# A change to a kernel

A Trainium2 kernel in raw Bass. Each change is traced through the code before it is run; then its result is given, and at the end why.

## The inputs

From the reference program:

~~~python
D_MODEL = 1024
BATCH = 1
SEQ = 256
DEPTH = 1
HEAD_DIM = 64
MIX_WIDTH = D_MODEL
RWKV_WIDTH = MIX_WIDTH // 2
MOBA_WIDTH = MIX_WIDTH - RWKV_WIDTH
RWKV_HEADS = RWKV_WIDTH // HEAD_DIM
MOBA_HEADS = MOBA_WIDTH // HEAD_DIM
DECAY_LORA = max(32, int(round(1.8 * D_MODEL ** 0.5 / 32)) * 32)
AAA_LORA = max(32, int(round(1.8 * D_MODEL ** 0.5 / 32)) * 32)
GATE_LORA = max(32, int(round(0.6 * D_MODEL ** 0.8 / 32)) * 32)
RWKV_LN_EPS = 64e-5
RWKV_PROJ = 3 * RWKV_WIDTH + DECAY_LORA + AAA_LORA + GATE_LORA
MOBA_PROJ = 3 * MOBA_WIDTH
IN_COLS = RWKV_PROJ + MOBA_PROJ
MOBA_BLOCK = 256
MOBA_TOPK = 3
MOBA_QUERY_CHUNK = 16
N_EXPERTS = 32
TOP_K = 4
D_FF = D_MODEL
SWIGLU_LIMIT = 7.0
SWIGLU_ALPHA = 1.702
EXPERT_ROWS = 128
NORM_EPS = 1e-6
N_MIXERS = 2
N_MEM = 256
MEM_HEADS = 4
MEM_HD = 64
SB_HEADS = 12
SB_HD = 64
SB_BLOCK = 128
HG_HEADS = 6
HG_DK = 128
HG_DV = 128
HG_CHUNK = 64
D_FF_2 = 4 * D_MODEL
D_MIX = SB_HEADS * SB_HD + MEM_HEADS * MEM_HD
LN_EPS = 1e-5
def setup_inputs(seed=0):
    out = dict(first_inputs(seed))
    for name, value in second_inputs(seed + 1).items():
        if name != "x":
            out[name + "_2"] = value
    return out
def setup_inputs(seed=0):
    import zlib
    import numpy as np
    out = dict(_drawn_inputs(seed))
    spreads = {}
    factors = {'norm1_g': 3.438,
     'rwkv_w_up': 8.0,
     'rwkv_k_k': 25.269,
     'rwkv_k_a': 3.539,
     'rwkv_ln_g': 18.589,
     'rwkv_ln_b': 45.591,
     'q_norm_g': 8.0,
     'k_norm_g': 8.0,
     'b_router': 30.878,
     'b_gate_up': 62.231,
     'b_down': 64.0,
     'ln_ffn_b_2': 2.782,
     'norm2_g': 4.894}
    for name, (base, spread) in spreads.items():
        noise = np.random.default_rng([zlib.crc32(name.encode()), seed]).standard_normal(out[name].shape)
        drawn = base * np.exp(spread * noise) if base else spread * noise
        out[name] = __import__('jax').numpy.asarray(drawn.astype(out[name].dtype))
    for name, factor in factors.items():
        out[name] = (out[name] * factor).astype(out[name].dtype)
    return out
~~~

## The kernel

This version passes the check below. Parts that the changes do not touch are left out, as marked.

~~~python
from contextlib import ExitStack
import math
import numpy as np
import concourse.bass as bass
from concourse import mybir
F32 = mybir.dt.float32
I32 = mybir.dt.int32
ALU = mybir.AluOpType
ACT = mybir.ActivationFunctionType
AX = mybir.AxisListType
P = 128
D = 1024
T = 256
KT = D // P
TT = T // P
HD = 64
RW = 512
RT = RW // P
LOW, GLOW = 64, 160
LORA = 2 * LOW + GLOW
E_N = 32
FF = 1024
SB_W = 768
FF2 = 4096
BIG = -1.0e30
EXP_HALF = math.exp(-0.5)
ATT_SCALE = HD ** -0.5
ALPHA = 2.0 ** 0.25
# ... lines 29 to 35 stand in the diff
CHUNKS_E = 6
N_MOE = E_N * CHUNKS_E
TOP_K = 4
N_ITEM = E_N + (T * TOP_K - 1) // CAP + 1
N_PRO = 22
LEVELS = [1, 2, 4, 8, 16, 32, 64]
ROW = {}
_r = 0
for _name, _n in [("b_ada", 48), ("c", 8), ("norm1_g", 8), ("norm2_g", 8), ("mu", 15), ("w0", 4), ("a0", 4),
                  ("k_k", 4), ("k_a", 4), ("r_k", 4), ("ln_g", 4), ("ln_b", 4), ("qn", 1), ("kn", 1)]:
    ROW[_name] = _r
    _r += _n
N_ROWS = _r
ROW2 = {"lnm_g": N_ROWS, "lnm_b": N_ROWS + 8, "lnf_g": N_ROWS + 16, "lnf_b": N_ROWS + 24}
N_ROWS2 = 32
N_FIRST = ROW["norm2_g"]
MILESTONES = {
    "tensor": [
        "par_turned", "xss", "mod_turned", "par2_turned", "lora_w", "lora_a", "lora_g", "kkss", "bonss", "qkss", "vturned",
        "biki_turned", "shift_0", "shift_1", "wsh_spread", "logits", "ranks",
    ],
    "scalar": [
        "sigc_ready", "h_ready", "tanh_ready", "gate_sig", "sg_ready", "a_ready", "kksq",
        "g_copied", "kk_norm", "decays", "fac_ready", "qk_rs", "vtok_ready", "biki_tok",
        "shift_out", "prob_e", "p1_copied",
    ],
    "vector": [
        "eps_ready", "xsq_d", "silc_ready", "mods_ready", "kk_raw", "q_ready", "fac_arg",
        "kk_ready", "rk_ready", "biki_ready", "qk_inv", "bonus_ready", "cen_ready", "y_ready",
        "shift_ready", "wsh_ready", "zeroed", "lbias_out", "neg_max", "sel_mask", "wt_ready", "npass_ready",
        "up_s0", "x_sums", "up_s1", "hid_s0", "up_s2", "hid_s1", "up_s3", "hid_s2", "up_s4", "hid_s3", "up_s5", "hid_s4",
        "up_s6", "hid_s5", "down_t0", "hid_s6", "down_t1", "hid_s7",
        "down_t2", "down_t3", "down_t4", "down_t5", "down_t6", "down_t7",
    ],
}
class Chain:
    def __init__(self, eng, sem):
        self.eng, self.sem, self.n = eng, sem, 0
    def add(self, ins):
        self.n += 1
        ins.then_inc(self.sem, 1)
    def wait(self):
        self.eng.wait_ge(self.sem, self.n)
    def link(self, ins):
        self.add(ins)
        self.wait()
def build(nc, a, out):
    ctx = ExitStack()
    with ctx:
        def sb(name, shape, dt=F32):
            return ctx.enter_context(nc.sbuf_tensor(name, shape, dt))
        sems = {}
        def S(name):
            if name not in sems:
                sems[name] = ctx.enter_context(nc.semaphore(name))
            return sems[name]
        passed = {e: 0 for e in MILESTONES}
        def mark(name):
            e = next(e for e in MILESTONES if name in MILESTONES[e])
            assert MILESTONES[e][passed[e]] == name, (e, name)
            passed[e] += 1
            return S(f"{e}_milestones"), 1
        def at(name):
            e = next(e for e in MILESTONES if name in MILESTONES[e])
            return S(f"{e}_milestones"), MILESTONES[e].index(name) + 1
        ring = sb("ring", [P, RING, SLOT])
        ident = sb("ident", [P, P])
        ones = sb("ones", [P, P])
        pos_tri = sb("pos_tri", [P, P])
        iota = sb("iota", [P, T])
        neg_tri = sb("neg_tri", [P, P])
        neg_ones = sb("neg_ones", [P, P])
        km = sb("km", [P, 2, T])
        vmem = sb("vmem", [P, 2, T])
        sb_neg = sb("sb_neg", [P, 3 * P])
        strip = sb("strip", [P, 62])
        par = sb("par", [P, N_ROWS + N_ROWS2])
        b_rout = sb("b_rout", [1, E_N])
        w_rout = sb("w_rout", [P, KT, E_N])
        id4 = sb("id4", [P, E_N])
# ... lines 116 to 141 left out
        hT = ring[:, 8, 0:KT * T].rearrange("p (k t) -> p k t", k=KT)
# ... lines 143 to 147 left out
        ws = ring[:, 4:8, :].rearrange("p a b -> p (a b)")
# ... lines 149 to 156 left out
        late = ring[:, 9, :]
# ... lines 158 to 193 left out
        sc_p = [view(work_f, 0, [2, 3 * P]), view(ring[:, 8, :], 0, [2, 3 * P])]
# ... lines 195 to 216 left out
        mod_acc = ([ring[:, 8, KT * T + 512 * i:KT * T + 512 * (i + 1)] for i in range(4)]
                   + [sb("mod_acc4", [P, 512])[:, :]]
                   + [ring[:, 8, 512 * i:512 * (i + 1)] for i in range(3)])
        x2sq = view(work_f, 1024, [KT, T])
        shift_d = view(work_f, 5384, [KT, P])
        act = view(work_f, 2048, [4, 2, CAP])
        act_tm = view(work_f, 2560, [512])
        xe = view(work_f, 3072, [4, 2, CAP])
        ended = view(work_f, 1024, [N_ITEM, E_N])[0:1, :, :]
        x_tm = mod_acc[4]
        ye = view(work_f, 3584, [512])
        sel = view(work_f, 4096, [TT, CAP])
        selw = view(work_f, 4224, [TT, 2, CAP])
        selT = view(work_f, 4480, [T])
        gt = view(work_f, 4736, [512])
        ut = view(work_f, 5248, [512])
        sgm = view(work_f, 5760, [512])
        one_e = view(work_f, 6272, [CAP])
        bgu = sb("bgu", [P, 512])[:, :]
        mem_tok = view(ws, 9984, [TT, D])
        memT = view(tok_f, 0, [KT, T])
        ws2 = ring[:, 3:7, :].rearrange("p a b -> p (a b)")
        sbq = view(ws2, 0, [6, T])
        sbk = view(ws2, 1536, [6, T])
        sbv = view(ws2, 3072, [TT, SB_W])
        qm = view(ws2, 4608, [2, T])
        ms = view(ws2, 5120, [4, T])
        mpt = view(ws2, 6144, [4, T])
        ee = [view(ws2, 7168 + 1024 * i, [2, 512]) for i in range(2)]
        sp = [view(ws2, 9216 + 1024 * i, [2, 512]) for i in range(2)]
        ln_rows = [view(ws2, 11264 + 1024 * j, [D]) for j in range(4)]
        hid = view(ws2, 0, [32, T])
        fr = view(ws2, 8192, [2, 2, T])
        dd = [view(work_f, 1024 * i, [2, 512]) for i in range(6)]
        hid_p = hid.rearrange("p (q a) t -> p q a t", a=2)
        s2m, s3m, s4m = [view(work_f, 2048 * j, [16, P]) for j in range(3)]
        spare = ring[:, 2, :]
        t_odd = [view(ws2, c0, [2, 512]) for c0 in (9216, 10240, 15360)]
        t_even = [view(spare, 1024 * j, [2, 512]) for j in range(3)]
        z_sums = [view(ws2, c0, [2, 512]) for c0 in (9216, 10240, 15360)]
        x_sums = [view(late, 1024 * j, [2, 512]) for j in range(3)]
        y_sums = [view(spare, 1024 * j, [2, 512]) for j in range(3)]
        wino = [z_sums, x_sums, y_sums]
        up_sums = [[v.rearrange("p a b -> p (a b)").rearrange("p (k n) -> p k n", k=4) for v in g]
                   for g in (y_sums, x_sums)]
        u_p1, u_2, u_3, u_4 = [view(spare, 3072 + 256 * j, [2, P]) for j in range(4)]
        x_t1, x_t2 = [view(late, 3072 + 512 * j, [4, P]) for j in range(2)]
        x_t3 = mod_acc[4].rearrange("p (k n) -> p k n", k=4)
        x_t4 = bgu.rearrange("p (k n) -> p k n", k=4)
        U_BANK = {1: (3, 0), 6: (0, 0), 2: (0, 1), 7: (1, 0), 5: (1, 1), 3: (2, 0), 4: (2, 1)}
        def up_part(i, pr):
            b, h = U_BANK[pr]
            return B((0 if i % 2 else 4) + b).rearrange("p (h q t) -> p h q t", h=2, q=2)[:, h, :, :]
        p1_out = view(ws2, 8192, [512])
        u2, u4 = view(spare, 3072, [512]), view(spare, 3584, [512])
        P_BANK = {1: 0, 6: 1, 5: 2, 2: 3, 3: 4, 7: 5, 4: 6}
        x3t = tok[:, :, :]
        def bank2(i):
            return B(i).rearrange("p (a b) -> p a b", a=2)
        def by_four(v):
            return v.rearrange("p (c q) -> p q c", c=4)
        def chunk_cols(w, c0, n):
            return w[:, c0:c0 + n].rearrange("(k p) n -> p k n", p=P)
        W_IN = [(1536, LORA), (512, 512), (0, 512), (1024, 512), (1824, 512), (2336, 512), (2848, 512)]
        MOBA_SMALL = [16, 52]
        PRO = ([("ada", i) for i in range(4)] + [("in", 0), ("in", 1)]
               + [v for i in range(5) for v in (("ada", 4 + i), ("in", 2 + i))]
               + [("mem", 0), ("ada", 9), ("out", 0), ("out", 1), ("ada", 10), ("ada", 11)])
        assert len(PRO) == N_PRO
        def pos(kind, i):
            return PRO.index((kind, i))
        def on_dve(n):
            return PRO[n][0] == "ada" and PRO[n][1] >= 4
        def halves_before(n):
            return 2 * sum(not on_dve(x) for x in range(n))
        def ada_rows(s):
            return ring[:, s, :].rearrange("p (k n) -> p k n", k=2)
        def pro_slot(n):
            return (n + 2) % PRO_RING
        def slot8(s, n=512):
            return ring[:, s, 0:KT * n].rearrange("p (k n) -> p k n", k=KT)
        def moe_slot(m):
# ... lines 299 to 306 stand in the diff
            return sum(len(W_SB[x]) if x < len(W_SB) else 1 for x in range(n % 4, n + 1, 4))
        block = ctx.enter_context(nc.Block())
        @block.sync
        def _(sp_):
            def load(dst, src, sem):
                nc.sync.dma_start(dst, src).then_inc(sem, 16)
            def pro_freed(n):
                if on_dve(n):
                    sp_.wait_ge(S("mod_acc"), PRO[n][1] - 3)
                else:
                    sp_.wait_ge(S("halves_used"), halves_before(n + 1))
            load(tok[:, :, :], a["x"][0].rearrange("(i p) d -> p i d", p=P), S("x_in"))
            for n in range(N_PRO):
                if n >= PRO_RING:
                    pro_freed(n - PRO_RING)
                s = pro_slot(n)
                kind, i = PRO[n]
                if n == 4:
                    load(mem_tok, a["mem_2"][0].rearrange("(i p) d -> p i d", p=P), S("mem_in"))
                if kind == "ada" and i < 4:
                    load(ada_rows(s), a["w_ada"][0, 2 * P * i:2 * P * (i + 1), 0:2048].rearrange("(k p) n -> p k n", p=P),
                         S(f"pro_in{s}"))
                elif kind == "ada":
                    load(slot8(s), chunk_cols(a["w_ada"][0], 512 * i, 512), S(f"pro_in{s}"))
                elif kind == "in":
                    c0, w = W_IN[i]
                    load(slot8(s, w), chunk_cols(a["w_in"][0], c0, w), S(f"pro_in{s}"))
                elif kind == "mem":
                    load(slot8(s), chunk_cols(a["w_mem_kv_2"][0], 0, 512), S(f"pro_in{s}"))
                else:
                    load(slot8(s), chunk_cols(a["w_out"][0], 512 * i, 512), S(f"pro_in{s}"))
                if n == 5:
                    load(wl[0:LOW, 0, :], a["rwkv_w_up"][0], S("wl_in"))
                    load(wl[LOW:P, 0, :], a["rwkv_a_up"][0], S("wl_in"))
                    load(wl[:, 1, :], a["rwkv_g_up"][0, 0:P, :], S("wl_in"))
                    load(wl[0:GLOW - P, 2, :], a["rwkv_g_up"][0, P:GLOW, :], S("wl_in"))
                if n == 9:
                    load(w_rout[:, :, :], a["w_router"][0].rearrange("(k p) n -> p k n", p=P), S("rout_in"))
                    load(b_rout[:, :], a["b_router"], S("rout_in"))
                    for q in range(4):
                        load(bgu[E_N * q:E_N * (q + 1), :], a["b_gate_up"][0, :, 512 * q:512 * (q + 1)], S("bias_in"))
            def moe_src(e, j):
                if j < 4:
                    h, c0 = j // 2, 2 * (j % 2)
                    return a["w_gate_up"][0, e, 512 * h:512 * (h + 1), :].rearrange(
                        "(p c) n -> p c n", c=4)[:, c0:c0 + 2, :]
                return a["w_down"][0, e, 512 * (j - 4):512 * (j - 3), :].rearrange("(p c) n -> p c n", c=4)
            def moe_src_dyn(e, j):
# ... lines 355 to 365 stand in the diff
                if s < 4:
                    pro_freed(N_PRO - PRO_RING + s)
                elif s < 8:
                    sp_.wait_ge(*at("y_ready"))
# ... lines 370 to 376 stand in the diff
                    sp_.wait_ge(S("e_gu"), g * 5 + [1, 2, 3, 5][j])
                else:
                    sp_.wait_ge(S("e_down"), g * 2 + (j - 3))
# ... lines 380 to 400 stand in the diff
                s = post_slot(n)
                if n < 4:
                    m = max(m for m in range(N_MOE) if moe_slot(m) == s)
                    freed(m % CHUNKS_E, g if m // CHUNKS_E == E_N - 1 else g_early)
                elif n < 9:
                    sp_.wait_ge(S("lin_done"), [2, 5, 6, 8, 10][n - 4])
                elif n < 11:
                    sp_.wait_ge(S("mix_done"), n - 6)
                elif n < 19:
                    sp_.wait_ge(S("up_done"), 2 * (n - 10))
                else:
                    sp_.wait_ge(S("down_used"), 2 * (n - 18))
                if n < 5:
                    c = 0
                    for c0, w in W_SB[n]:
                        load(slot8(s)[:, :, c:c + w], chunk_cols(a["w_in_sb_2"][0], c0, w), S(f"moe_in{s}"))
                        c += w
                elif n < 7:
                    load(slot8(s), chunk_cols(a["w_out_2"][0], 512 * (n - 5), 512), S(f"moe_in{s}"))
                elif n < 15:
                    load(slot8(s), chunk_cols(a["w_up_2"][0], 512 * (n - 7), 512), S(f"moe_in{s}"))
                else:
                    r0 = 512 * (n - 15)
                    load(ring[:, s, :].rearrange("p (k n) -> p k n", k=4),
                         a["w_down_2"][0, r0:r0 + 512, :].rearrange("(k p) n -> p k n", p=P), S(f"moe_in{s}"))
            for i in range(TT):
                for h in range(2):
                    sp_.wait_ge(S("out_ready"), 2 * i + h + 1)
                    nc.sync.dma_start(out[0, i * P:(i + 1) * P, 512 * h:512 * (h + 1)],
                                      tok[:, i, 512 * h:512 * (h + 1)]).then_inc(S("out_stored"), 16)
            sp_.wait_ge(S("out_stored"), 16 * 4)
        @block.gpsimd
        def _(g):
            ch = Chain(g, S("pool_chain"))
            g_ = nc.gpsimd
            g_.memset(prow3, 0.0).then_inc(S("pool_stage"), 1)
            ch.link(g_.memset(ident[:, :], 0.0))
            ch.link(g_.affine_select(out=ident[:, :], in_=ident[:, :], pattern=[[-1, P]], base=0, channel_multiplier=1,
                                     compare_op=ALU.not_equal, fill=1.0))
            ch.link(g_.memset(ones[:, :], 1.0))
            for b in range(2):
                ch.link(g_.memset(praw[b][:, :, 0:1], 0.0))
            g.sem_inc(S("pool_stage"), 1)
            ch.link(g_.memset(blk[:, :], 0.0))
            ch.link(g_.memset(id4[:, :], 0.0))
            ch.link(g_.memset(pos_tri[:, :], 1.0))
            ch.link(g_.memset(lvl, 0.0))
            ch.link(g_.memset(lvl0n, 0.0))
            ch.link(g_.memset(mask_b[:, 0:P], 1.0))
            ch.link(g_.memset(mask_b[:, P:2 * P], -1.0))
            ch.link(g_.memset(mask_k[:, :], 1.0))
            ch.link(g_.memset(neg_tri[:, :], -1.0))
            ch.link(g_.memset(neg_ones[:, :], -1.0))
            ch.link(g_.memset(sb_neg[:, :], 0.0))
            ch.wait()
            def select(v, pattern, base, mult, op, fill=0.0):
                ch.link(g_.affine_select(out=v, in_=v, pattern=pattern, base=base, channel_multiplier=mult,
                                        compare_op=op, fill=fill))
            for q in range(4):
                select(id4[:, :], [[-1, E_N]], -E_N * q, 1, ALU.not_equal, 1.0)
            ch.link(g_.memset(blk[0:HD, 0:HD], 1.0))
            ch.link(g_.memset(blk[HD:P, HD:P], 1.0))
            select(pos_tri[:, :], [[1, P]], 0, -1, ALU.is_gt)
            for m in (mask_b, mask_k):
                select(m[:, 0:P], [[1, P]], 0, -1, ALU.is_gt)
                select(m[:, P:2 * P], [[1, P]], 0, -1, ALU.is_ge)
            select(neg_tri[:, :], [[-1, P]], 0, 1, ALU.is_ge)
            select(sb_neg[:, 0:T], [[1, T]], 0, -1, ALU.is_gt, BIG)
            select(sb_neg[:, T:3 * P], [[1, P]], 0, -1, ALU.is_gt, BIG)
            ch.link(g_.iota(iota[:, :], pattern=[[1, T]], base=0, channel_multiplier=0,
                           allow_small_or_imprecise_dtypes=True))
            ch.link(g_.iota(alibi[:, 0:P], pattern=[[1, P]], base=0, channel_multiplier=-1,
                           allow_small_or_imprecise_dtypes=True))
            ch.link(g_.iota(alibi[:, P:3 * P], pattern=[[1, T]], base=-P, channel_multiplier=-1,
                           allow_small_or_imprecise_dtypes=True))
            for n, b in enumerate(LEVELS):
                v = lvl[:, n, :].rearrange("p (j x) -> p j x", x=2 * b)[:, :, b:2 * b]
                ch.link(g_.memset(v, -1.0 if n == 0 else 1.0))
            ch.link(g_.memset(lvl0n.rearrange("p (j x) -> p j x", x=2)[:, :, 0:1], -1.0))
            ch.wait()
# ... lines 481 to 514 left out
        def _(pe):
# ... lines 516 to 532 left out
            def arrived(n):
                pe.wait_ge(S(f"pro_in{pro_slot(n)}"), 16 * (sum(pro_slot(x) == pro_slot(n) for x in range(n + 1))))
# ... lines 535 to 568 left out
            def proj(n, job):
# ... lines 570 to 572 left out
                for half in range(2):
# ... lines 574 to 578 left out
                    for jj in range(2):
                        j = 2 * half + jj
                        m = min(P, w0 - j * P)
                        if m <= 0:
                            continue
# ... lines 584 to 948 left out
                        last = mm(B(0)[CAP * h:CAP * (h + 1), :], sel[:, ti, :],
                                  tok[:, ti, 512 * h:512 * (h + 1)], start=ti == 0, stop=ti == TT - 1)
                last.then_inc(S("e_gather"), 1)
            def turn_x(g):
                pe.wait_ge(S("e_xtm"), g)
                for c in range(4):
                    last = tr(B(0)[:, c * P:(c + 1) * P], x_tm[:, c * P:(c + 1) * P])
                last.then_inc(S("e_xturn"), 1)
            def scatter():
                for c in range(4):
                    for h in range(2):
                        m = 4 * h + c
                        last = mm(bank2(4 + m // 2)[:, m % 2, :], ye[CAP * h:CAP * (h + 1), c * P:(c + 1) * P],
                                  selT[CAP * h:CAP * (h + 1), :], start=False, stop=False,
                                  skip_group_check=True)
                return last
            pe.wait_ge(S("h2tok_d"), 4)
            gather(1)
            zero(4)
            pe.wait_ge(*at("npass_ready"))
            zero(5)
            turn_x(1)
            pe.wait_ge(S("bias_in"), 16 * 5)
            pg = pe.alloc_register("pe_pg")
            pe.reg_mov(pg, 0)
            def expert(pieces, landed, passes):
                slots = [moe_slot(m) for m in pieces]
                n = pe.value_load(passes, min_val=1, max_val=T // CAP)
                with pe.Fori(0, n):
                    g = pe.snap(pg)
                    pe.reg_add(pg, pg, 1)
                    pe.wait_ge(S("e_one"), g + 1)
                    pe.wait_ge(S("e_xe"), g + 1)
                    pe.wait_ge(S("e_selT"), g + 1)
                    for u in range(2):
                        for h in range(2):
                            r0 = E_N * (2 * u + h)
                            mm(B(1 + u)[CAP * h:CAP * (h + 1), :], one_e[r0:r0 + E_N, :], bgu[r0:r0 + E_N, :],
                               start=True, stop=False)
                    def gate_up(k, u):
                        w = ring[:, slots[k // 2], :].rearrange("p (k n) -> p k n", k=2)
                        for h in range(2):
                            c0 = FF * u + 512 * h
                            ins = mm(B(1 + u)[CAP * h:CAP * (h + 1), :], xe[:, k % 4, k // 4, :],
                                     w[:, k % 2, c0:c0 + 512], start=False, stop=k == KT - 1)
                        return ins
                    for c in range(3):
                        landed(c)
                        for k in (2 * c, 2 * c + 1):
                            for u in range(2):
                                last = gate_up(k, u)
                        last.then_inc(S("e_gu"), 1)
                    landed(3)
                    for u in range(2):
                        for k in (6, 7):
                            last = gate_up(k, u)
                        last.then_inc(S("e_gu"), 1)
                    gather(g + 2)
                    pe.wait_ge(S("e_ye"), g + 1)
                    scatter()
                    pe.wait_ge(S("e_act"), g + 1)
                    for c in range(4):
                        last = tr(B(3)[:, c * P:(c + 1) * P], act_tm[:, c * P:(c + 1) * P])
                    last.then_inc(S("e_actturn"), 1)
                    pe.wait_ge(S("e_selw"), g + 1)
                    for ti in range(TT):
                        last = tr(B(1)[:, ti * P:(ti + 1) * P], selw[:, ti, :, :].rearrange("p a b -> p (a b)"))
                    last.then_inc(S("e_selturn"), 1)
                    turn_x(g + 2)
                    pe.wait_ge(S("e_actT"), g + 1)
                    for h in range(2):
                        mm(B(3)[CAP * h:CAP * (h + 1), :], one_e[0:E_N, :], b_down[:, 512 * h:512 * (h + 1)],
                           start=True, stop=False)
                    for k in range(KT):
                        if k % 4 == 0:
                            landed(4 + k // 4)
                        w = ring[:, slots[4 + k // 4], :].rearrange("p (k n) -> p k n", k=4)
                        for h in range(2):
                            last = mm(B(3)[CAP * h:CAP * (h + 1), :], act[:, k % 4, k // 4, :],
                                      w[:, k % 4, 512 * h:512 * (h + 1)], start=False, stop=k == KT - 1)
# ... lines 1029 to 1046 stand in the diff
            pe.wait_ge(S("e_selT"), g + 1)
            scatter().then_inc(S("moe_done"), 1)
            def arrived2(n):
                pe.wait_ge(S(f"moe_in{post_slot(n)}"), 16 * (moe_loads(post_slot(n)) + post_count(n)))
            def post_w(n):
                return slot8(post_slot(n))
            evac = [("lin_a", 1), ("lin_a", 2), ("lin_d", 1), ("lin_d", 2), ("lin_a", 3), ("lin_a", 4),
                    ("lin_d", 3), ("lin_d", 4), ("lin_d", 5), ("lin_d", 6)]
            def job_bank(j):
                if j >= 2:
                    pe.wait_ge(S(evac[j - 2][0]), evac[j - 2][1])
                return j % 2
            def lin_rows(j, n, c0):
                b = job_bank(j)
                arrived2(n)
                for jj in range(2):
                    for k in range(KT):
                        if j == 0 and jj == 0:
                            pe.wait_ge(S("x3"), k + 1)
                        last = mm(bank2(b)[:, jj, :], post_w(n)[:, k, c0 + jj * P:c0 + (jj + 1) * P], xT[:, k, :],
                                  start=k == 0, stop=k == KT - 1)
                last.then_inc(S("lin_done"), 1)
            def sb_scores(i):
                for par_ in range(2):
                    b, p0 = 2 + 2 * (i % 2) + par_, HD * par_
                    q, k = sbq[p0:p0 + HD, i, :], sbk[p0:p0 + HD, i, :]
                    mm(B(b)[:, 0:T], k[:, 0:P], q, start=True, stop=False, skip_group_check=True)
                    last = mm(B(b)[:, T:3 * P], k[:, P:T], q[:, P:T], start=False, stop=False, skip_group_check=True)
                last.then_inc(S("sb_s"), 1)
            def sb_sums(i):
                pe.wait_ge(S("sb_sp"), i + 1)
                for par_ in range(2):
                    b = 2 + 2 * (i % 2) + par_
                    mm(B(b)[:, 0:3 * P], neg_tri[:, :], sp[i % 2][:, par_, 0:3 * P], start=False, stop=False,
                       skip_group_check=True)
                    last = mm(B(b)[:, P:T], neg_ones[:, :], sp[i % 2][:, par_, T:3 * P], start=False, stop=True,
                              skip_group_check=True)
                last.then_inc(S("sb_acc"), 1)
            def sb_out(i):
                pe.wait_ge(S("sb_w"), i + 1)
                o = B([0, 1, 6, 7, 2, 3][i])
                for par_ in range(2):
                    h, p0 = 2 * i + par_, HD * par_
                    mm(o[p0:p0 + HD, 0:T], sbv[:, 0, h * HD:(h + 1) * HD], dd[i][:, par_, 0:T],
                       start=True, stop=False, skip_group_check=True)
                    last = mm(o[p0:p0 + HD, P:T], sbv[:, 1, h * HD:(h + 1) * HD], dd[i][:, par_, T:3 * P],
                              start=False, stop=True, skip_group_check=True)
                last.then_inc(S("sb_o"), 1)
            def mem_scores(i):
                for par_ in range(2):
                    p0 = HD * par_
                    for ti in range(TT):
                        last = mm(B(6 + par_)[:, ti * T:(ti + 1) * T], qm[p0:p0 + HD, i, ti * P:(ti + 1) * P],
                                  km[p0:p0 + HD, i, :], start=True, stop=True)
                last.then_inc(S("mem_s"), 1)
            def mem_turn(i):
                pe.wait_ge(S("mem_p"), i + 1)
                for par_ in range(2):
                    for mi in range(2):
                        for ti in range(TT):
                            last = tr(B(6 + par_)[:, (mi * 2 + ti) * P:(mi * 2 + ti + 1) * P],
                                      ms[:, 2 * par_ + ti, mi * P:(mi + 1) * P])
                last.then_inc(S("mem_t"), 1)
            def mem_values(i):
                pe.wait_ge(S("mem_tc"), i + 1)
                for par_ in range(2):
                    h, p0 = 2 * i + par_, HD * par_
                    for mi in range(2):
                        last = mm(B(6)[p0:p0 + HD, 0:T], vmem[:, mi, h * HD:(h + 1) * HD], mpt[:, 2 * par_ + mi, :],
                                  start=mi == 0, stop=mi == 1)
                last.then_inc(S("mem_o"), 1)
            pe.wait_ge(S("act_free"), 1)
            lin_rows(0, 0, 0)
            lin_rows(1, 0, T)
            pe.wait_ge(S("lin_a"), 1)
            mem_scores(0)
            lin_rows(2, 1, 0)
            for b in range(4):
                for jj in range(2):
                    for i in range(TT):
# ... lines 1127 to 1200 left out
            def up_first(job, i):
                for jj in range(2):
                    for k in range(KT):
                        if job == 0 and jj == 0 and i == 1:
                            pe.wait_ge(S("x4_d" if k & 2 else "x4_a"), k // 4 * 2 + k % 2 + 1)
                        c0 = (2 * job + jj) * P
                        last = mm(bank2(job)[:, jj, i * P:(i + 1) * P], post_w(7)[:, k, c0:c0 + P],
# ... lines 1208 to 1248 left out
            def down_piece(t):
                return ring[:, post_slot(15 + t), :].rearrange("p (q a h n) -> p q a h n", q=2, a=2, h=2)
# ... lines 1251 to 1280 left out
        def _(ac):
# ... lines 1282 to 1305 left out
            for name, key in [("qn", "q_norm_g"), ("kn", "k_norm_g")]:
                for c0 in (0, HD):
                    dma(prow3[ROW[name] - N_FIRST:ROW[name] - N_FIRST + 1, c0:c0 + HD], a[key], S("par_in"))
# ... lines 1309 to 1409 left out
            def moba_exp(i):
                ac.wait_ge(S("moba_m"), i + 1)
                o = MOBA_SMALL[i % 2]
                for par_ in range(2):
                    for ti in range(TT):
                        v = sc_p[i % 2][:, par_, 0:P] if ti == 0 else sc_p[i % 2][:, par_, P:3 * P]
                        c0 = o + ti * 2 + par_
                        last = A(v, v, ACT.Exp, bias=small[:, c0:c0 + 1], scale=ATT_SCALE,
                                 accum_out=small[:, c0 + 4:c0 + 5])
# ... lines 1419 to 1616 left out
        def _(ve):
# ... lines 1618 to 1641 left out
            def ada_sum(r, bank):
                ve.wait_ge(S("ada_turned"), r + 1)
                c0 = 16 * (r + 1)
                V.tensor_tensor(mods[:, c0:c0 + 16].rearrange("p (g j) -> p j g", g=4),
                                B(bank).rearrange("p (j g r) -> p j g r", j=4, g=4)[:, :, :, 0],
                                par[:, c0:c0 + 16].rearrange("p (g j) -> p j g", g=4), ALU.add)\
# ... lines 1648 to 1662 left out
            def mix_chunk(pr, dst, mu0, widths, copied):
# ... lines 1664 to 1667 left out
                full = sum(w == P for w in widths)
                ch.add(V.tensor_tensor(k2[:, 0:full, :], pr[:, 0:full, 0:T], pr[:, 0:full, 1:T + 1], ALU.subtract))
                if full < n:
                    w = widths[-1]
                    ch.add(V.tensor_tensor(k2[0:w, full, :], pr[0:w, full, 0:T], pr[0:w, full, 1:T + 1],
# ... lines 1673 to 1679 left out
            def mod_piece(x, k0=0, k1=KT):
                n = pos("ada", x)
                w, acc = slot8(pro_slot(n)), mod_acc[x - 4]
                if k0 == 0:
                    ve.wait_ge(S(f"pro_in{pro_slot(n)}"), 16 * sum(pro_slot(y) == pro_slot(n) for y in range(n + 1)))
# ... lines 1685 to 2074 left out
            def up_weight_sums(i):
# ... lines 2076 to 2079 left out
                ve.wait_ge(S(f"moe_in{post_slot(n)}"), 16 * (moe_loads(post_slot(n)) + post_count(n)))
# ... lines 2081 to 2114 left out
            def weight_sums(t):
                n = 15 + t
                w = ring[:, post_slot(n), :].rearrange("p (q a h n) -> p q a h n", q=2, a=2, h=2)
                b11, b12, b21, b22 = w[:, :, 0, 0, :], w[:, :, 0, 1, :], w[:, :, 1, 0, :], w[:, :, 1, 1, :]
                t1, t2, t4 = wino[t % 3]
                ve.wait_ge(S(f"moe_in{post_slot(n)}"), 16 * (moe_loads(post_slot(n)) + post_count(n)))
# ... lines 2121 to 2211 left out
def kernel(**inputs):
# ... lines 2213 to 2216 left out
    for name, value in inputs.items():
        if name in _UNUSED:
            continue
# ... lines 2220 to 2226 left out
~~~

## The check

Each version is built for the chip and then run in the instruction-level simulator with its race detector on. The run must end, and the outputs must be finite and agree with the reference within bounds. A version can fail by a data race, a semaphore race, a deadlock, NaN or inf, wrong values, a read of memory that it has not written, or a refusal by the build. The simulator fills memory that was never written with NaN and refuses most reads of bytes that still belong to an earlier tile.

## Change 1, to the kernel above

~~~diff
--- before.py
+++ after.py
@@ -29,7 +29,7 @@
 CAP = 64
 RING = 10
 PRO_RING = 4
-FILL = [2, 3, 7, 4, 5, 6, 0, 1, 9, 8]
+FILL = [2, 3, 4, 5, 6, 7, 0, 1, 8, 9]
 POST_SLOTS = [7, 0, 1, 8]
 SLOT = 4096
 UNROLL = 5
@@ -299,8 +299,15 @@
             return FILL[m % RING]
         W_SB = [[(2304, T), (0, T)], [(768, 512)], [(256, 512)], [(1280, 512)], [(1792, 512)]]
         N_POST = len(W_SB) + 2 + 8 + 8
+        def moe_whole(m):
+            return m >= RING and m % CHUNKS_E < 4 and m // CHUNKS_E < E_N - 1
+        def moe_sem(m):
+            return moe_slot(m) - (m % CHUNKS_E in (1, 3))
+        def moe_landed(m):
+            last = m + (m % CHUNKS_E in (0, 2)) if m < RING or moe_whole(m) else m
+            return sum(moe_sem(x) == moe_sem(m) and not (moe_whole(x) and x % 2) for x in range(last + 1))
         def moe_loads(s):
-            return sum(moe_slot(m) == s for m in range(N_MOE))
+            return sum(moe_sem(x) == s and not (moe_whole(x) and x % 2) for x in range(N_MOE))
         def post_slot(n):
             return POST_SLOTS[n % 4]
         def post_count(n):
@@ -355,11 +362,13 @@
                 if j < 4:
                     h, c0 = j // 2, 2 * (j % 2)
                     return a["w_gate_up"][0, bass.ds(e, 1), 512 * h:512 * (h + 1), :].rearrange(
-                        "o (p c) n -> p (o c) n", c=4)[:, c0:c0 + 2, :]
+                        "o (p c) n -> p (o c) n", c=4)
                 return a["w_down"][0, bass.ds(e, 1), 512 * (j - 4):512 * (j - 3), :].rearrange(
                     "o (p c) n -> p (o c) n", c=4)
             def moe_dst(m):
                 s, j = moe_slot(m), m % CHUNKS_E
+                if moe_whole(m):
+                    return ring[:, s:s + 2, :].rearrange("p a (k n) -> p (a k) n", k=2)
                 return ring[:, s, :].rearrange("p (k n) -> p k n", k=2 if j < 4 else 4)
             for m in range(RING):
                 s = moe_slot(m)
@@ -370,7 +379,7 @@
                 elif s == 8:
                     sp_.wait_ge(*at("logits"))
                     sp_.wait_ge(S("mod_sum"), 2)
-                load(moe_dst(m), moe_src(m // CHUNKS_E, m % CHUNKS_E), S(f"moe_in{moe_slot(m)}"))
+                load(moe_dst(m), moe_src(m // CHUNKS_E, m % CHUNKS_E), S(f"moe_in{moe_sem(m)}"))
             sp_.wait_ge(*at("npass_ready"))
             def freed(j, g):
                 if j < 4:
@@ -380,21 +389,28 @@
             def last_of(e):
                 return sp_.value_load(last_pass[0:1, bass.ds(e, 1)], min_val=0, max_val=N_ITEM - 2)
             step = UNROLL * CHUNKS_E
-            full = (N_MOE - RING) // step
+            full = (N_MOE - RING) // step - 1
             with sp_.Fori(0, full) as i:
                 for c in range(step):
                     m = RING + c
                     if c % CHUNKS_E == 0:
                         g = last_of(i * UNROLL + c // CHUNKS_E)
-                    freed(c % CHUNKS_E, g)
+                    if moe_whole(m) and m % 2:
+                        continue
+                    freed(c % CHUNKS_E + moe_whole(m), g)
                     load(moe_dst(m), moe_src_dyn(i * UNROLL + m // CHUNKS_E, m % CHUNKS_E),
-                         S(f"moe_in{moe_slot(m)}"))
+                         S(f"moe_in{moe_sem(m)}"))
             for c in range(full * step, N_MOE - RING):
                 m = RING + c
                 if c % CHUNKS_E == 0:
                     g = last_of(c // CHUNKS_E)
-                freed(c % CHUNKS_E, g)
-                load(moe_dst(m), moe_src(m // CHUNKS_E, m % CHUNKS_E), S(f"moe_in{moe_slot(m)}"))
+                if moe_whole(m) and m % 2:
+                    continue
+                freed(c % CHUNKS_E + moe_whole(m), g)
+                if moe_whole(m):
+                    load(moe_dst(m), moe_src_dyn(m // CHUNKS_E, m % CHUNKS_E), S(f"moe_in{moe_sem(m)}"))
+                else:
+                    load(moe_dst(m), moe_src(m // CHUNKS_E, m % CHUNKS_E), S(f"moe_in{moe_sem(m)}"))
             g_early = last_of(E_N - 2)
             g = last_of(E_N - 1)
             for n in range(N_POST):
@@ -1029,18 +1045,18 @@
                         if k % 4 == 3:
                             last.then_inc(S("e_down"), 1)
             rounds = E_N // UNROLL
-            per_round = UNROLL * CHUNKS_E // RING
             with pe.Fori(0, rounds) as i:
                 for j in range(UNROLL):
                     pieces = range(CHUNKS_E * j, CHUNKS_E * (j + 1))
                     def landed(c):
                         m = pieces[c]
-                        pe.wait_ge(S(f"moe_in{moe_slot(m)}"), i * (16 * per_round) + 16 * (m // RING + 1))
+                        a_round = moe_landed(m + 2 * UNROLL * CHUNKS_E) - moe_landed(m + UNROLL * CHUNKS_E)
+                        pe.wait_ge(S(f"moe_in{moe_sem(m)}"), i * (16 * a_round) + 16 * moe_landed(m))
                     expert(pieces, landed, npass[0:1, bass.ds(i * UNROLL + j, 1)])
             for e in range(rounds * UNROLL, E_N):
                 pieces = range(CHUNKS_E * e, CHUNKS_E * (e + 1))
                 def landed(c):
-                    pe.wait_ge(S(f"moe_in{moe_slot(pieces[c])}"), 16 * (pieces[c] // RING + 1))
+                    pe.wait_ge(S(f"moe_in{moe_sem(pieces[c])}"), 16 * moe_landed(pieces[c]))
                 expert(pieces, landed, npass[0:1, e:e + 1])
             g = pe.snap(pg)
             pe.wait_ge(S("e_ye"), g + 1)
~~~

### Trace

1. The hunks in order.
- FILL becomes `[2, 3, 4, 5, 6, 7, 0, 1, 8, 9]`, which alters the ring slot of each expert piece.
- New `moe_whole`, `moe_sem` and `moe_landed`, and a new `moe_loads`: pieces j=0,1 and j=2,3 share the semaphore of the lower slot, and some pairs become one DMA.
- `moe_src_dyn` loses its `c0:c0 + 2` slice, and `moe_dst` spans two slots when whole.
- The first ten loads increment `moe_sem`.
- The dynamic loop has `full` lowered by one and skips odd whole pieces; the tail follows the same rule.
- The PE waits use `moe_landed`, with `a_round` counts per trip.

2. Are pairs adjacent? Expert e starts at m=6e, which is even, and FILL at even indices gives 2, 4, 6, 0, 8 with the next entry one higher. So pieces (0,1) and (2,3) always occupy (s, s+1) with s even, and `moe_slot(m) - 1` is the lower slot for j=1 and 3. Odd semaphores receive j=5 only; even ones receive pairs and j=4.

3. Shapes of a whole load. The destination is `ring[:, s:s + 2, :]` as [128, 4, 2048]; the source without the slice is `"o (p c) n -> p (o c) n"` with c=4, also [128, 4, 2048]. Slot s receives c=0,1 and slot s+1 receives c=2,3, as the two separate pieces did. Is the unsliced source ever used for a piece that is not whole with j<4? In the loop m runs 10..39, all of experts below 31, so j<4 is always whole. In the tail the other case takes `moe_src`, which keeps its slice. The shapes agree.

4. FILL against the first ten waits. Slots 2 and 3 take `pro_freed(20)` and `pro_freed(21)`, slots 4 to 7 wait `y_ready`, slots 0 and 1 `pro_freed(18)` and `pro_freed(19)`, slot 8 waits `logits` and `mod_sum`. Slot 9 has no wait of its own, but its load now issues later, behind slot 8's waits. Nothing is loosened there.

5. Loop bounds. (192-10)//30 - 1 = 5, so the dynamic trips cover m=10..159, and the tail c=150..181 covers m=160..191. The first tail c is a multiple of 6, so `g` is reloaded. The largest dynamic expert is 4·5 + 39//6 = 26, which is m=159. No piece is lost or doubled.

6. Freeing. For a whole even m, c is even and the old tenants are pieces c and c+1, so `freed(c % CHUNKS_E + 1, g)` waits for the later. For c%6=0 that is e_gu g·5+2, for 2 it is g·5+5, for 4 it is e_down g·2+2. Each covers both tenants, so no overwrite follows.

7. PE counts. Semaphore 2: m=0 and 1 give 2 loads, m=10 (j=4) one, m=20 (whole) one, m=30 (whole) one. `moe_landed(0)`=2 and `moe_landed(30)`=5, a difference of 3; `moe_landed(60)-moe_landed(30)` is also 3. Semaphore 6: m=4 gives 1, then 14, 24, 34, so 4 at m=34, difference 3. Semaphore 7: m=5 gives 1, m=35 gives 2, difference 1, as only j=5 counts. Semaphore 0: m=6,7 give 2, then 16, 26, 36 make 5. The formula holds for first, middle and last trips (m up to 179).

8. Sharing among the first ten. m=0 and m=1 both increment `moe_in2`, in flight together. `moe_landed(0)` uses `last = m + 1`, so the wait is 32, the full sum of both. No partial threshold exists there. Later loads on semaphore 2 wait for `freed`, which follows a PE wait that saw the total; the count is settled by then.

9. The last expert, m=186..191. `moe_whole` needs `m // CHUNKS_E < E_N - 1`, and 186//6 = 31, so these are separate loads. `moe_slot(186)`=FILL[6]=0 and `moe_slot(187)`=FILL[7]=1, yet `moe_sem` gives 0 for both. What does PE wait for at piece 0? m is neither below RING nor whole, so `last` is m itself: `moe_landed(186)` counts up to 186 only. Call it 16·N; `moe_landed(187)` is N+1.

10. Is the load of 187 held until 186 has landed, or until PE has passed that wait? For 186, c=176 and c%6=2: `freed(2, g)`, e_gu at g·5+3, g from `last_of(29)`. For 187, c=177: `freed(3, g)`, e_gu at g·5+5 of the same expert 29. Both are met by expert 29's last pass. No wait ties 187 to 186's completion, nor to expert 31's `landed(0)`. So two DMAs on `moe_in0` may be in flight while PE waits for 16·N. The Trainium skill's DMA page says one semaphore shared by two in-flight DMAs can pass the earlier threshold on the later one's engine completions, and that completion is not FIFO per issuing engine. Being on the sync queue therefore does not close this. PE may read slot 0 before it is filled.

11. The second pair repeats it: 188 sits in slot 8 and 189 in slot 9, both on `moe_in8`. For 188, c=178 gives `freed(4)`, e_down g·2+1; for 189 `freed(5)`, g·2+2. Again nothing follows 188's landing.

12. The post loads add to it. n=1 uses slot 0; its old tenant is m=186, j=0, so it waits only for e_gu g·5+1 of expert 31 and then increments `moe_in0`. PE's `landed(1)` waits on `moe_in0` for 16·(N+1) and comes after that e_gu increment. The post load's increments can meet the wait meant for 187. n=3 does the same on `moe_in8` after e_gu g·5+3, against `landed(3)`.

13. The final totals `16 * (moe_loads + post_count)` count every load on the semaphore, and for slot 1 only j=5 pieces, so the post waits are sound. `bass.ds(e, 1)` with a plain integer in the tail selects one expert and shows no rule broken.

14. Weighing. Addresses, shapes, slot freeing and steady-state counts all hold for experts 0 to 30. The last expert keeps separate loads on a shared semaphore and waits for the intermediate count, with no order between the two increments; this stands on every schedule. The possible stale weights are a consequence on some schedules only. The forecast is that the race detector reports a semaphore race on `moe_in0` around m=186 and m=187.

Verdict before the run: it fails with a semaphore race (chance of passing: 7 in 100).

### Result

The version failed with a semaphore race.

~~~text
SemaphoreRace: PE (I-3086) waits for semaphore $116 moe_in0 >= 320, which can be met by SP (I-529) (incremented it to 320) and also by SP (I-533) (incremented it to 336): on hardware the wait may pass after either.
~~~

## Trying a fix

Step 10 already found it: `moe_sem` puts 186 and 187 on `moe_in0`. Piece 186 brings 320, which PE awaits; 187 brings 336. Steps 11 and 12 name the same slip on `moe_in8` and in the post loads. Separate loads need separate semaphores.

~~~diff
--- before.py
+++ after.py
@@ -303,5 +303,5 @@
             return m >= RING and m % CHUNKS_E < 4 and m // CHUNKS_E < E_N - 1
         def moe_sem(m):
-            return moe_slot(m) - (m % CHUNKS_E in (1, 3))
+            return moe_slot(m) - (m % CHUNKS_E in (1, 3) and m // CHUNKS_E < E_N - 1)
         def moe_landed(m):
             last = m + (m % CHUNKS_E in (0, 2)) if m < RING or moe_whole(m) else m
~~~

Pieces 187 and 189 move to `moe_in1` and `moe_in9`, where six earlier j=5 loads make each wait 112. Those loads and their PE waits precede the new increments through `freed`. Post loads n=1, 2 and 3 each follow the PE wait on their own semaphore. `moe_landed` and `moe_loads` recount from `moe_sem`, so totals stay matched. The remaining risk is a hidden fault in the post phase or in left-out users of the slots. Chance of passing: 89 in 100.

The patched version passed the check.

The pass confirms that moving 187 and 189 leaves waits the detector accepts; the patched version was not run on a chip. The patch cures the fault and keeps every merged load and both load loops; the waits for 187 and 189 move to their own semaphores. "Separate loads need separate semaphores" is too wide: m=0 and m=1 are separate loads that share `moe_in2`, safely, because PE waits for their full total. The printed code shows no further place to mend.

## Why change 1 failed

The deciding rule is the message's, and the Trainium skill's DMA page supports it: an increment that a wait does not count must be ordered after that wait or after the increments that it counts, or it may meet the wait in their place. Before the change each piece counted on its own slot's semaphore. A slot's next load there waited, through `freed`, for PE to have used the old piece, and so followed PE's wait for it.

A chip could be harmed: that page reports stale reads when two in-flight DMAs share a semaphore. That outcome here is not run.

The trace in hindsight. The forecast was right. Steps 9 and 10 decided it, and both hold. Step 9's N is 20.

Step 6 is false in "For c%6=0 that is e_gu g·5+2": a whole even m has c%6 of 2 or 4. c%6=0 is j=4, loaded singly after `freed(0, g)`, g·5+1. The values given for 2 and 4 hold. Step 1 is too wide in saying that FILL alters the slot of each piece: the entries at indices 0, 1, 6 and 7 keep slots 2, 3, 0 and 1.

The failing run settles the `moe_in0` pair. The pair 188 and 189 in step 11 and the post loads in step 12 were not reported by it; both follow from the code. The patched version has neither: 187 and 189 leave those semaphores, and load n=2 on `moe_in1` waits for g·5+2, after `landed(1)`.

To carry over. When paired loads are merged onto one semaphore, check the pieces exempted from merging: if two still share it unordered, a wait for the first one's count can be met by the second.
